# A change to a kernel

A Trainium2 kernel in raw Bass. Each change is traced through the code before it is run; then its result is given, and at the end why.

## The inputs

From the reference program:

~~~python
D_MODEL = 1024
BATCH = 1
SEQ = 128
DEPTH = 2
DEC_BATCH = 1
DEC_SEQ = 512
PAST_LEN = 128
GRID_W = 64
N_EVEN = (DEPTH + 1) // 2
N_ODD = DEPTH // 2
NA_HEADS = 8
NA_HEAD_DIM = 64
NA_ROWS = 8
NA_COLS = 16
MLA_HEADS = 8
MLA_Q_RANK = 384
MLA_KV_RANK = 256
MLA_NOPE_DIM = 64
MLA_ROPE_DIM = 32
MLA_V_DIM = 64
RET_HEADS = 4
RET_DK = D_MODEL // RET_HEADS
RET_DV = 2 * D_MODEL // RET_HEADS
RET_CHUNK = 128
FFN_DIM = ((8 * D_MODEL // 3 + 127) // 128) * 128
N_MOD = 9
Q_BLOCK = 128
ROPE_BASE = 10000.0
EPS = 1e-6
NA_WIDTH = NA_HEADS * NA_HEAD_DIM
MLA_OUT = MLA_HEADS * MLA_V_DIM
EVEN_IN = 3 * NA_WIDTH + MLA_Q_RANK + MLA_KV_RANK + MLA_ROPE_DIM
RET_IN = 2 * RET_HEADS * RET_DK + 3 * RET_HEADS * RET_DV
kernel_name = 'hybrid_diffusion_na_mla_retention_step'
_drawn_inputs = setup_inputs
def setup_inputs(seed: int = 0) -> dict:
    key = jax.random.key(seed)
    ks = iter(jax.random.split(key, 32))
    f32 = jnp.float32
    D = D_MODEL
    def nrm(shape, scale):
        return jax.random.normal(next(ks), shape, f32) * scale
    base_decay = jnp.log(1.0 - 2.0 ** (-5.0 - jnp.arange(RET_HEADS, dtype=f32)))
    return {
        'x_prompt': nrm((BATCH, SEQ, D), 1.0),
        'x_sample': nrm((DEC_BATCH, DEC_SEQ, D), 1.0),
        'c': nrm((DEC_BATCH, D), 1.0),
        'cache_na_k': nrm((DEC_BATCH, N_EVEN, PAST_LEN, NA_HEADS, NA_HEAD_DIM), 1.0),
        'cache_na_v': nrm((DEC_BATCH, N_EVEN, PAST_LEN, NA_HEADS, NA_HEAD_DIM), 1.0),
        'cache_mla_ckv': nrm((DEC_BATCH, N_EVEN, PAST_LEN, MLA_KV_RANK), 1.0),
        'cache_mla_krope': nrm((DEC_BATCH, N_EVEN, PAST_LEN, MLA_ROPE_DIM), 1.0),
        'state_ret': nrm((DEC_BATCH, N_ODD, 2, RET_HEADS, RET_DK, RET_DV), 0.5),
        'c_ctx': nrm((D,), 1.0),
        'norm_g': 1.0 + nrm((DEPTH, 3, D), 0.05),
        'ada_w': nrm((DEPTH, D, N_MOD * D), 0.5 * D ** -0.5),
        'ada_b': nrm((DEPTH, N_MOD * D), 0.02),
        'ffn_w13': nrm((DEPTH, 2, D, 2 * FFN_DIM), D ** -0.5),
        'ffn_w2': nrm((DEPTH, 2, FFN_DIM, D), FFN_DIM ** -0.5),
        'mix_w_in': nrm((N_EVEN, D, EVEN_IN), D ** -0.5),
        'mla_q_norm': 1.0 + nrm((N_EVEN, MLA_Q_RANK), 0.05),
        'mla_kv_norm': 1.0 + nrm((N_EVEN, MLA_KV_RANK), 0.05),
        'mla_w_uq': nrm((N_EVEN, MLA_Q_RANK, MLA_HEADS * (MLA_NOPE_DIM + MLA_ROPE_DIM)), MLA_Q_RANK ** -0.5),
        'mla_w_ukv': nrm((N_EVEN, MLA_KV_RANK, MLA_HEADS * (MLA_NOPE_DIM + MLA_V_DIM)), MLA_KV_RANK ** -0.5),
        'na_rpb': nrm((N_EVEN, NA_HEADS, 2 * NA_ROWS - 1, 2 * NA_COLS - 1), 0.05),
        'mix_w_out': nrm((N_EVEN, NA_WIDTH + MLA_OUT, D), (NA_WIDTH + MLA_OUT) ** -0.5),
        'ret_w_in': nrm((N_ODD, D, RET_IN), D ** -0.5),
        'ret_log_decay': base_decay[None, None, :] * (1.0 + nrm((N_ODD, 2, RET_HEADS), 0.1)),
        'ret_w_out': nrm((N_ODD, RET_HEADS * RET_DV, D), (RET_HEADS * RET_DV) ** -0.5),
        'final_norm_g': 1.0 + nrm((D,), 0.05),
    }
def setup_inputs(seed=0):
    import zlib
    import numpy as np
    out = dict(_drawn_inputs(seed))
    spreads = {}
    factors = {'cache_na_k': 3.336,
     'cache_mla_ckv': 6.46,
     'cache_mla_krope': 8.0,
     'mla_q_norm': 8.0,
     'na_rpb': 64.0}
    for name, (base, spread) in spreads.items():
        noise = np.random.default_rng([zlib.crc32(name.encode()), seed]).standard_normal(out[name].shape)
        drawn = base * np.exp(spread * noise) if base else spread * noise
        out[name] = __import__('jax').numpy.asarray(drawn.astype(out[name].dtype))
    for name, factor in factors.items():
        out[name] = (out[name] * factor).astype(out[name].dtype)
    return out
~~~

## The kernel

This version passes the check below. Parts that the changes do not touch are left out, as marked.

~~~python
import math
from contextlib import ExitStack
import numpy as np
import concourse.bass as bass
from concourse import mybir
D = 1024
P = 128
KD = D // P
NCTX, NLAT, PAST = 128, 512, 128
T = NCTX + NLAT
HT = T // 2
NT = T // P
# ... lines 13 to 16 left out
RH, DK, DV = 4, 256, 512
F = 2816
FT = F // P
ROUNDS = (6, 6, 6, 4)
LAST = len(ROUNDS) - 1
NMOD = 9
EPS = 1e-6
RING = 4
LEAD = 2
BW = 1024
F0 = [sum(ROUNDS[:r]) for r in range(len(ROUNDS))]
PER = [BW // (nf * P) for nf in ROUNDS]
RB = [2 * F0[r] + sum(KD // per for per in PER[:r]) for r in range(len(ROUNDS))]
FFN_BLOCKS = 2 * FT + sum(KD // per for per in PER)
CLASSIC = (4, 2, 2, 2)
T_PAIR = (1, 0, 0, 0)
EM_BLOCKS = 31
# ... lines 34 to 41 left out
ADA_FFN = [sum(ADA_UP[q]) + ADA_GATE[q] + sum(ADA_DN[q]) for q in range(4)]
# ... lines 43 to 45 left out
FFN_AT = [0, FFN_BLOCKS + EM_BLOCKS, 2 * FFN_BLOCKS + EM_BLOCKS,
          3 * FFN_BLOCKS + EM_BLOCKS + RH * RET_HEAD_BLOCKS]
EM_AT = FFN_BLOCKS
RET_AT = 3 * FFN_BLOCKS + EM_BLOCKS
# ... lines 50 to 56 stand in the diff
NA_WINDOW = {1: (0, 192), 2: (64, 256), 3: (192, 256), 4: (320, 192)}
NA_CHUNKS = {1: [(0, 0), (64, 6), (192, 4)], 2: [(0, 1), (128, 2), (256, 4)],
# ... lines 59 to 66 left out
class Head:
    def __init__(self, hd):
        self.qk = RET_AT + (16 + RET_HEAD_BLOCKS * (hd - 1) if hd else 0)
# ... lines 70 to 86 stand in the diff
    return 0 if k == 0 else 1 + (k - 1) % 2
def summed(nn, k, h=0):
    return SQ_ADDS[nn] + (k if k < MH[nn] else k + h * (KD - MH[nn]))
# ... lines 90 to 94 left out
FFN_X = [0, 48, 80, 144]
EM_X, RET_X = 32, 112
def pair_block(q, r, u):
    return FFN_AT[q] + RB[r] + 2 * u
def down_block(q, r, m):
    return FFN_AT[q] + RB[r] + 2 * ROUNDS[r] + m // PER[r]
# ... lines 101 to 106 left out
def seventh(q, f):
    return sum(FT - c for c in CLASSIC[:q]) + f - CLASSIC[q]
def weight_slots(q, shift):
    last_use = {}
    for n in range(FFN_AT[q] - RING, FFN_AT[q]):
        for half in range(2):
            last_use[2 * ((n + shift) % RING) + half] = (n, ("block", n))
    slot, after = {}, {}
    at, turn = 2 * ((FFN_AT[q] + shift) % RING), FFN_AT[NFFN] + 1
# ... lines 116 to 137 left out
    for hd in range(RH):
# ... lines 139 to 160 left out
def build(nc, a):
# ... lines 162 to 164 left out
    with ctx:
# ... lines 166 to 313 left out
        wt_load = [sem(f"wt_load{i}") for i in range(RING)]
        wt_hi, wt_lo = sem("wt_hi"), sem("wt_lo")
        wt_free = sem("wt_free")
# ... lines 317 to 331 left out
        x_h0, dn_half = sem("x_h0"), sem("dn_half")
        n_var, n_pow, n_diag, n_rb = sem("n_var"), sem("n_pow"), sem("n_diag"), sem("n_rb")
# ... lines 334 to 357 left out
        r_rope, r_ev, r_kt, r_ktev = sem("r_rope"), sem("r_ev"), sem("r_kt"), sem("r_ktev")
# ... lines 359 to 367 left out
        SLOTS, AFTER, SHIFT = [], [], [0]
        for q in range(NFFN):
            slot, after, shift = weight_slots(q, SHIFT[-1])
# ... lines 371 to 380 left out
        def done(n):
            return n + RING + 1
        def raw_of(kind, n):
            return raw[:, PLACE[(kind, n)] % RING, :]
        def loaded(engine, kind, n):
            at = PLACE[(kind, n)]
            engine.wait_ge(wt_load[at % RING], 16 * (at // RING + 1))
# ... lines 388 to 401 left out
        def wait_slot(engine, q, key):
            kind, *user = AFTER[q][key]
            if kind == "block":
                engine.wait_ge(wt_free, done(user[0]))
            elif user[1] < 5:
                engine.wait_ge(left_free, 5 * user[0] + user[1] + 1)
            else:
                engine.wait_ge(wt_free, done(user[2] + user[1] - 5))
# ... lines 410 to 445 left out
        def _(sp):
# ... lines 447 to 455 left out
            for i, (kind, n) in enumerate(ORDER):
# ... lines 457 to 463 left out
                if kind == "w":
                    cols = block_cols(n)
                    sp.dma_start(raw[:, i % RING, 0:cols], a["ws"][n][:, 0:cols]).then_inc(wt_load[i % RING], 16)
                else:
                    sp.dma_start(raw[:, i % RING, :], a["ada"][2 * KD + n]).then_inc(wt_load[i % RING], 16)
# ... lines 469 to 474 left out
            sp.wait_ge(r_sxout, 16 * 2 * RH)
        @block.gpsimd
        def _(pool):
            def add_square(nn, k, h):
                pool.wait_ge(sq_done, squared(nn, k, h or 0))
                if summed(nn, k, h or 0) > 1:
                    pool.wait_ge(sq_add, summed(nn, k, h or 0) - 1)
                acc_sq, new_sq = ((tmp_q[:, i, :] if h is None else half_of(tmp_q[:, i, :], h))
                                  for i in (0, sq_slot(k)))
                pool.tensor_tensor(acc_sq, acc_sq, new_sq, ALU.add).then_inc(sq_add, 1)
# ... lines 485 to 488 left out
            def norm_pow(nn):
                if nn:
                    for k in range(1, MH[nn]):
                        add_square(nn, k, None)
                    for k in range(MH[nn], KD):
# ... lines 494 to 503 stand in the diff
                    add_square(nn, KD - 1, 1)
                    if low:
# ... lines 506 to 511 stand in the diff
                pool.wait_ge(h_hi, chunk(nn, h, k))
# ... lines 513 to 534 left out
            pool.wait_ge(wt_free, done(pair_block(0, LAST, ROUNDS[LAST] - 1) + 1))
# ... lines 536 to 579 left out
            for hd in range(RH):
# ... lines 581 to 584 left out
                for i, (t, s, reads, makes) in enumerate(STEPS):
                    g = NSTEP * hd + i
                    if reads:
                        def q_decay(j, tt, ss):
                            if j == 0:
                                pool.wait_ge(r_tab, 4 * hd + 4)
                                pool.wait_ge(r_rope, 4 * hd + 4)
# ... lines 592 to 627 left out
        def _(act):
            def split(n, slot=None):
                if n >= NBLOCKS:
                    return
                loaded(act, "w", n)
                act.wait_ge(wt_free, n + 1)
                act.activation(w2[:, slot_of(n), 0, :], raw_of("w", n), ACT.Copy).then_inc(wt_hi, 1)
# ... lines 635 to 654 left out
            def norm_sq(k, nn, ready, h=None):
                if not nn:
                    act.wait_ge(x_ld[k // 2], 16)
                elif h == 0:
                    act.wait_ge(x_h0, X_H0[nn] + k - MH[nn] + 1)
                else:
                    act.wait_ge(x_upd, ready + k + 1)
                if k >= 3:
                    act.wait_ge(sq_add, summed(nn, k - 2, h or 0))
                elif nn:
# ... lines 665 to 669 left out
            def after_chunk(nn, h, k, ready):
                if nn and h == 0 and k == 2:
# ... lines 672 to 683 stand in the diff
                        if nn in NORM_BEFORE:
                            for c0, c1, st in half_parts(h):
                                ins = act.activation(h_value(h, k)[:, c0 - h * HT:c1 - h * HT], tmp_u[:, k % 4, c0:c1],
                                                     ACT.Identity, bias=mod[:, NMOD * l + 3 * s, k, st:st + 1])
                            ins.then_inc(h_val, 1)
                            act.wait_ge(h_val, 16 * NORM_BEFORE.index(nn) + 8 * h + k + 1)
                            act.activation(half_of(h2[:, k, 0, :], h), h_value(h, k), ACT.Copy).then_inc(h_hi, 1)
                            after_chunk(nn, h, k, ready)
                            continue
                        odd = k % 2
                        for c0, c1, st in half_parts(h):
                            ins = act.activation(tmp_u[:, k % 4, c0:c1] if odd else h2[:, k, 0, c0:c1],
                                                 tmp_u[:, k % 4, c0:c1], ACT.Identity,
                                                 bias=mod[:, NMOD * l + 3 * s, k, st:st + 1])
                        if odd:
                            ins.then_inc(h_sum, 1)
                            act.wait_ge(h_sum, 8 * (nn == 4) + 4 * h + k // 2 + 1)
                            ins = act.activation(half_of(h2[:, k, 0, :], h), half_of(tmp_u[:, k % 4, :], h), ACT.Copy)
                        ins.then_inc(h_hi, 1)
# ... lines 703 to 710 stand in the diff
            def first_result(sg, s):
                act.wait_ge(left_free, 5 * sg + 1)
# ... lines 713 to 718 left out
            def first_pairs(q, r, u):
# ... lines 720 to 726 left out
                elif seven:
# ... lines 728 to 733 left out
                act.wait_ge(wt_free, done(n + 1))
# ... lines 735 to 754 left out
            def seven_products(q, r, u):
# ... lines 756 to 784 left out
                act.wait_ge(wt_free, done(n))
# ... lines 786 to 793 left out
            def ffn(q):
                nn, n0, xb = NORM_AFTER[q], down_block(q, LAST, 0), FFN_X[q] + 8 * LAST
# ... lines 796 to 810 left out
                        for m in range(7):
                            left_high(q, f, n, m)
# ... lines 813 to 826 stand in the diff
            act.activation(sc.rearrange("p k s -> p (k s)"), cc, ACT.Silu).then_inc(sc_done, 1)
            for b in range(4, ADA1, 2):
                act.dma_start(ada1[b // 2], a["ada"][b:b + 2].rearrange("b p c -> p b c")
                              ).then_inc(ada1_load[b // 2], 16)
            for k in range(MH[0]):
                norm_sq(k, 0, 0)
            for h in range(2):
                for k in range(MH[0], KD):
                    norm_sq(k, 0, 0, h)
            for j in range(2):
                act.wait_ge(ada_op, 16 * (j + 1))
                act.activation(acc[0:2, j, :], bank2(j)[0:2, :], ACT.Copy).then_inc(ada_rowc, 1)
                if j == 0:
# ... lines 840 to 846 stand in the diff
            act.wait_ge(h_lo, 16)
# ... lines 848 to 851 left out
            for e in range(13):
                if e:
                    split(n0 + e + LEAD, (n0 + e + LEAD) % RING)
                act.wait_ge(wt_free, done(n0 + e))
                src = pair(EM_PAIR[e])
# ... lines 857 to 873 left out
            for j in range(5):
                split(n0 + 13 + j + LEAD, (n0 + 13 + j + LEAD) % RING)
            act.wait_ge(wt_free, done(n0 + 13))
# ... lines 877 to 921 left out
            def o_part(p, base):
                act.wait_ge(pv_mm, 10 * (base + p) + 10)
                if p == 0:
                    act.wait_ge(wt_free, done(n0 + 21))
# ... lines 926 to 929 left out
            for t in range(len(V_AT)):
                if t < len(V_AT) - 1:
                    act.wait_ge(v_mm, t + 1)
                else:
                    act.wait_ge(wt_free, done(n0 + 17))
# ... lines 935 to 962 left out
            split(n0 + 22 + LEAD, (n0 + 22 + LEAD) % RING)
            for t in range(6):
                if t < 5:
                    act.wait_ge(vb_mm, t + 1)
                else:
                    act.wait_ge(wt_free, done(n0 + 22))
                act.activation(va[:, t, :], ps[:, 2 + t, :], ACT.Copy).then_inc(vb_ev, 1)
            for p in range(4):
                n = n0 + 23 + p
                split(n + LEAD, (n + LEAD) % RING)
# ... lines 973 to 976 left out
                act.wait_ge(wt_free, done(n))
# ... lines 978 to 987 left out
            pt_evac(2 * NU - 1)
# ... lines 989 to 1001 stand in the diff
            act.wait_ge(st_mm, 10)
# ... lines 1003 to 1007 left out
            def lead(n):
                split(n + LEAD, (n + LEAD) % RING)
            def begin(hd):
                if hd:
                    lead(HEADS[hd].qk)
                lead(HEADS[hd].qk + 1)
# ... lines 1014 to 1018 left out
                for s in range(2):
                    c = s * RH + hd
                    act.activation(rtab[:, s, :], rcon[:, s, :], ACT.Exp, scale=lgn[:, c:c + 1]).then_inc(r_tab, 1)
                for s in range(2):
                    c = s * RH + hd
# ... lines 1024 to 1026 left out
                lead(HEADS[hd].qk + 2)
                lead(HEADS[hd].qk + 3)
            begin(0)
            for hd in range(RH):
                H = HEADS[hd]
                for u in range(4):
                    lead(H.v + u)
                act.wait_ge(wt_free, done(H.v + 3))
                for t in range(NT):
                    act.activation(rv[:, t, :], ps[:, H.banks[t], :], ACT.Copy).then_inc(r_ev, 1)
                act.wait_ge(r_tab, 4 * hd + 4)
                for s in range(2):
                    for u in range(4):
                        lead((H.gb if s else H.gf) + u)
                        for t in RET_KT[u] if s == 0 else ():
                            act.wait_ge(r_kt, NT * hd + t + 1)
                            for d in range(2):
                                ins = act.activation(rkt[:, d, t, :], ps[:, 5 + t % 3, 0:DK], ACT.Copy,
                                                     scale=kdec[:, d * RH + hd:d * RH + hd + 1])
                            ins.then_inc(r_ktev, 1)
                    act.wait_ge(wt_free, done((H.gb if s else H.gf) + 3))
                    for t in range(NT):
                        act.activation(rg[:, s, t, :], ps[:, (5 + t) % 8 if s else H.banks[t], :], ACT.Silu
# ... lines 1050 to 1060 left out
                if hd + 1 < RH:
                    begin(hd + 1)
                act.wait_ge(r_yc, hd + 1)
                act.activation(g2[:, 0:4, 0, 0:NCTX], ps[:, 0, :].rearrange("p (j t) -> p j t", j=4), ACT.Copy)
                for j in range(4):
# ... lines 1066 to 1078 stand in the diff
        @block.vector
        def _(dve):
# ... lines 1081 to 1085 left out
            def split(n):
                if n < NBLOCKS:
                    dve.wait_ge(wt_hi, n + 1)
                    slot, cols = slot_of(n), block_cols(n)
                    dve.tensor_tensor(w2[:, slot, 1, 0:cols], raw_of("w", n)[:, 0:cols],
                                      w2[:, slot, 0, 0:cols].bitcast(fp32), ALU.subtract).then_inc(wt_lo, 1)
# ... lines 1092 to 1126 left out
            def half_diag(nn, h):
                dve.wait_ge(n_pow, 2 * nn + h + 1)
                dve.tensor_tensor(hdiag[0:ST], ident[0:ST, 0:ST].rearrange("p (o c) -> p o c", o=1)
                                  .to_broadcast([ST, NS, ST]),
                                  nrs[0:ST, NS * h:NS * h + NS].rearrange("p (t o) -> p t o", o=1)
                                  .to_broadcast([ST, NS, ST]), ALU.mult).then_inc(n_diag, 1)
# ... lines 1133 to 1137 left out
            def half_lines(nn, h, l, s, after):
                xn = x_cols if nn < 2 else x
                dve.wait_ge(n_rb, 2 * nn + h + 1)
                for k in range(KD + 2):
                    if k < KD:
                        if k >= 4 and nn in NORM_BEFORE:
                            dve.wait_ge(h_val, 16 * NORM_BEFORE.index(nn) + 8 * h + k - 3)
                        elif k >= 4:
                            low_done(dve, nn, h, k - 4)
                        for c0, c1, st in half_parts(h):
                            ins = dve.scalar_tensor_tensor(tmp_u[:, k % 4, c0:c1], xn[:, k, c0:c1], amul[:, k, st:st + 1],
                                                           pair(2)[:, c0:c1], ALU.mult, ALU.mult)
                        ins.then_inc(n_u, 1)
                    if k >= 2 and k % 2 == 0:
                        dve.wait_ge(h_hi, chunk(nn, h, k - 2))
                        if nn in NORM_BEFORE:
                            ins = dve.tensor_tensor(half_of(h2[:, k - 2, 1, :], h), h_value(h, k - 2),
                                                    half_of(h2[:, k - 2, 0, :], h).bitcast(fp32), ALU.subtract)
                        for c0, c1, st in half_parts(h) if nn not in NORM_BEFORE else ():
                            ins = dve.scalar_tensor_tensor(h2[:, k - 2, 1, c0:c1], tmp_u[:, (k - 2) % 4, c0:c1],
                                                           mod[:, NMOD * l + 3 * s, k - 2, st:st + 1],
                                                           h2[:, k - 2, 0, c0:c1].bitcast(fp32), ALU.add, ALU.subtract)
                        ins.then_inc(h_lo, 1)
                    if k in after:
                        after[k]()
            def half_out(h, after):
                dve.wait_ge(n_rb, 12 + h + 1)
                for k in range(KD):
# ... lines 1166 to 1168 left out
                    if k in after:
                        after[k]()
            def add_half(m, h, pr, g, count):
                xn = x_cols if count <= EM_X else x
                if count > 8:
                    dve.wait_ge(x_upd, count - 8)
                for c0, c1, st in half_parts(h):
# ... lines 1176 to 1191 stand in the diff
                    dve.wait_ge(x_upd, count - 8)
                for part, st in ((ctx_of, 0), (lat_of, 1)):
# ... lines 1194 to 1310 left out
            def seven_products(q, r, u):
# ... lines 1312 to 1318 left out
                def first_half_out(f, n, s):
                    dve.wait_ge(wt_free, done(n + 1))
# ... lines 1321 to 1383 left out
            def ffn(q, l, s):
                nn, n0, xb = NORM_AFTER[q], down_block(q, LAST, 0), FFN_X[q] + 8 * LAST
                for r, nf in enumerate(ROUNDS):
# ... lines 1387 to 1398 left out
                    for m in range(KD):
                        d = down_block(q, r, m)
                        dve.wait_ge(wt_free, done(d))
# ... lines 1402 to 1404 left out
                        elif nxt[1] < CLASSIC[q]:
                            if m < 6:
                                split(nxt[2] + m - 4)
                        elif m == 4:
                            left_low(*nxt, 0)
                            left_first_sum(*nxt)
                        elif m == 5:
# ... lines 1412 to 1415 left out
                        elif m == 6:
# ... lines 1417 to 1422 left out
                        ada_blocks(int(m < ADA_DN[q][r]))
# ... lines 1424 to 1446 stand in the diff
            NORM_LS = [(0, 1), (1, 0), (1, 1)]
            def last_projection(nn, n0, out_at, g, xb, l, s):
# ... lines 1449 to 1469 stand in the diff
            for k in range(1, MH[0]):
# ... lines 1471 to 1474 left out
            for h in range(2):
                for k in range(MH[0], KD):
# ... lines 1477 to 1492 left out
            half_lines(0, 0, 0, 0, {1: shift_out})
            half_lines(0, 1, 0, 0, {3: lambda: split(2)})
# ... lines 1495 to 1520 left out
            dve.wait_ge(wt_free, done(n0 + 13))
# ... lines 1522 to 1596 left out
            for j in range(4):
                split(n0 + 18 + j + LEAD)
                dve.wait_ge(wt_free, done(n0 + 18 + j))
# ... lines 1600 to 1635 left out
            def rotate(dst, e, scaled, count, pr):
# ... lines 1637 to 1652 left out
                dve.tensor_tensor(lat_of(dst), lat_of(dst), rtmp, ALU.add
                                  ).then_inc(r_rope, 1)
                dve.wait_ge(r_rope, count)
            def query_key(hd, e):
# ... lines 1657 to 1659 left out
                dve.wait_ge(wt_free, done(n))
# ... lines 1661 to 1665 left out
            for hd in range(RH):
                H = HEADS[hd]
# ... lines 1668 to 1734 left out
                for j in range(4):
                    n = H.out + j
                    split(n + LEAD)
                    dve.wait_ge(wt_free, done(n))
# ... lines 1739 to 1742 left out
        def _(pe):
            def have(n, i=None):
                pe.wait_ge(wt_lo, n + 1 if i is None else i * RING + (n + 1))
            def ch_tile(n, pr, rhs, cols=P, kts=KD, base=0, width=HT, start_wait=None, free=True):
                slot = slot_of(n)
                for k in range(kts):
                    if start_wait:
                        start_wait(k)
                    for wi, ri in ((0, 0), (0, 1), (1, 0)):
                        for half in range(2):
                            at = base + k * cols
                            mm = pe.matmul(pair_half(pr, half, width),
                                           w2[:, slot, wi, at:at + cols], rhs(k, ri)[:, half * width:(half + 1) * width],
                                           start=(k == 0 and wi == 0 and ri == 0),
                                           stop=(k == kts - 1 and wi == 1))
                if free:
                    mm.then_inc(wt_free, 1)
                return mm
            def ch_tiles(ns, prs, h_wait):
                for k in range(KD):
                    h_wait(k)
                    for n, pr in zip(ns, prs):
# ... lines 1765 to 1770 left out
                        if k == KD - 1:
                            mm.then_inc(wt_free, 1)
            def of_h(k, ri):
# ... lines 1774 to 1788 left out
            def half_rb(nn, h):
                pe.wait_ge(n_diag, 2 * nn + h + 1)
                pe.matmul(pair_half(2, h), ones[0:ST, :], hdiag[0:ST].rearrange("p t c -> p (t c)"),
                          start=True, stop=True).then_inc(n_rb, 1)
            def halves(ns, prs, nn):
                for h in range(2):
# ... lines 1795 to 1801 stand in the diff
                            for wi, ri in ((0, 0), (0, 1), (1, 0)):
                                mm = pe.matmul(pair_half(pr, h), w2[:, slot_of(n), wi, k * P:(k + 1) * P],
                                               half_of(h2[:, k, ri, :], h), start=(k == 0 and wi == 0 and ri == 0),
                                               stop=(k == KD - 1 and wi == 1))
                            if h and k == KD - 1:
                                mm.then_inc(wt_free, 1)
# ... lines 1808 to 1820 left out
            def seven_products(q, r, u):
                f, n, s = F0[r] + u, pair_block(q, r, u), u % 2
                sg, first = seventh(q, f), f == CLASSIC[q]
                def multiply(m, bank, rhs, start):
                    if m < 5:
                        pe.wait_ge(left_lo, 5 * sg + m + 1)
                    else:
                        have(n + m - 5)
# ... lines 1829 to 1835 left out
                    mm.then_inc(left_free if m < 5 else wt_free, 1)
# ... lines 1837 to 1864 left out
            def first_two(q, r):
                nf = ROUNDS[r]
                pe.wait_ge(up_free, FT * q + F0[r] + nf + 1)
                for m in range(2):
                    have(down_block(q, r, m))
                    down_part(q, r, m, m, 0, nf - 1)
            def ffn(q, nn):
                for r, nf in enumerate(ROUNDS):
                    for u in range(nf):
# ... lines 1874 to 1881 left out
                        if f == 0:
                            halves((n, n + 1), (0, 1), nn)
# ... lines 1884 to 1888 left out
                    for m in range(KD):
                        have(down_block(q, r, m))
                        if m >= 4:
                            pe.wait_ge(x_upd, FFN_X[q] + 8 * r + m - 3)
                        down_part(q, r, m, m % 4, nf - 1 if m < 2 else 0, nf).then_inc(wt_free, 1)
                nn, n0, xb, nf = NORM_AFTER[q], down_block(q, LAST, 0), FFN_X[q] + 8 * LAST, ROUNDS[LAST]
                for m in range(MH[nn]):
                    have(n0 + m // 2)
# ... lines 1897 to 1917 stand in the diff
                if q == 3:
                    half_sum(6, 1)
                    half_rb(6, 1)
            NORM_AFTER = [1, 3, 4, 6]
# ... lines 1922 to 1945 left out
            half_rb(0, 1)
# ... lines 1947 to 1955 stand in the diff
                ch_tile(n0 + e, EM_PAIR[e], of_h)
                j = e - 6
# ... lines 1958 to 1966 left out
            def tok_tiles(n_first, blocks, src, ktot, tiles, bank_of, wait_of, ones_tile=tok_tile, after=None,
                          tile_done=None):
                for u in range(blocks):
                    n = n_first + u
                    have(n)
# ... lines 1972 to 1982 left out
                    mm.then_inc(wt_free, 1)
# ... lines 1984 to 2069 left out
            tok_tiles(n0 + 14, 4, of_h, KD, range(len(V_AT)), lambda t: V_BANK[t], v_wait,
# ... lines 2071 to 2073 left out
            def out_proj(n, xb, lag, lo, pairs=None, before_last_pair=None):
                for j in range(4):
                    have(n + j)
                    for v in range(2):
                        m = 2 * j + v
                        if m >= lag:
                            pe.wait_ge(x_upd, xb + m - lag + 1)
                        if m == 3 and before_last_pair is not None:
                            before_last_pair()
                        pr = pairs[m % lag] if pairs is not None else (m + 1) % lag
                        mm = ch_tile(n + j, pr, of_g, kts=4, base=v * 4 * P, free=False, start_wait=(
                            lambda k: pe.wait_ge(o_lo, lo + k + 1)) if m == 0 else None)
                    mm.then_inc(wt_free, 1)
            def last_out_proj(n, xb, lo, nn):
                for m in range(MH[nn]):
                    j, v = divmod(m, 2)
                    have(n + j)
                    if m >= 3:
# ... lines 2092 to 2113 stand in the diff
            out_proj(n0 + 18, EM_X, 4, 0)
            def ckv_tile(ap, t):
# ... lines 2116 to 2118 left out
            tok_tiles(n0 + 22, 1, lambda k, ri: ckv2[:, k, ri, :], 2, range(6), lambda t: 2 + t,
                      lambda t: pe.wait_ge(x_upd, EM_X + 5 + t // 2), ckv_tile, None, vb_mm)
            pe.wait_ge(c_lo, 5)
            for p in range(4):
                n = n0 + 23 + p
                have(n)
                for c in range(3 * p, 3 * p + 3):
                    if c == 0:
                        pe.wait_ge(x_upd, EM_X + 8)
                    elif c < 4:
# ... lines 2129 to 2136 left out
                    if c % 3 < 2:
                        ch_tile(n, c % 4, lambda k, ri: cq2[:, k, ri, :], kts=3, base=c % 3 * 3 * P, free=False
                                ).then_inc(mp_mm, 1)
                    else:
                        ch_tile(n, c % 4, lambda k, ri: ckv2[:, k, ri, :], kts=2, base=6 * P, width=(PAST + T) // 2)
# ... lines 2142 to 2145 left out
                        score_mm(NU, False)
            attend(NU, 2 * NU, False)
# ... lines 2148 to 2163 stand in the diff
                def transposed_keys(t):
                    pe.wait_ge(r_rope, 4 * hd + 4)
# ... lines 2166 to 2180 left out
                def between(u):
                    for t in RET_KT[u]:
                        transposed_keys(t)
                    for t in RET_AT_TILES[u]:
                        chunk_scores(t)
                tok_tiles(H.gf, 4, of_h, KD, range(NT), lambda t: H.banks[t],
                          lambda t: pe.wait_ge(r_ev, 15 * hd + t + 1), after=between)
                def gb_wait(t):
                    if t < 3:
                        pe.wait_ge(r_atev, NT * (hd + 1))
                    else:
                        pe.wait_ge(r_ev, 15 * hd + 5 + H.banks.index((5 + t) % 8) + 1)
                tok_tiles(H.gb, 4, of_h, KD, range(NT), lambda t: (5 + t) % 8, gb_wait)
# ... lines 2194 to 2227 left out
                def next_query_key(e):
# ... lines 2229 to 2231 left out
                    if e == 3:
                        pe.wait_ge(r_rope, 4 * (hd + 1) + 3)
                    ch_tile(HEADS[hd + 1].qk + e, HEADS[hd + 1].pairs[e], of_h)
                last = hd == RH - 1
                if not last:
                    for e in range(3):
                        next_query_key(e)
                    pe.wait_ge(r_rope, 4 * (hd + 1) + 2)
# ... lines 2240 to 2248 left out
                if not last:
                    next_query_key(3)
                    out_proj(H.out, RET_X + 8 * hd, 4, 8 + 4 * hd, RET_PAIRS,
                             lambda: pe.wait_ge(r_rope, 4 * (hd + 1) + 4))
# ... lines 2253 to 2422 left out
~~~

## The check

Each version is built for the chip and then run in the instruction-level simulator with its race detector on. The run must end, and the outputs must be finite and agree with the reference within bounds. A version can fail by a data race, a semaphore race, a deadlock, NaN or inf, wrong values, a read of memory that it has not written, or a refusal by the build. The simulator fills memory that was never written with NaN and refuses most reads of bytes that still belong to an earlier tile. The race detector takes semaphore waits and drains, with what follows from them, as order. Queue order serves between TensorE's matmuls and transposes, except in the row-tile case below; on another engine it does not order a compute instruction's write after an earlier compute instruction's read, whatever the distance. It also counts as data races, when nothing orders them, two engines on one PSUM bank and 32-partition quadrant, reads included; two matmuls from different row tiles of one tiling mode into one bank and quadrant; and two Pool instructions in which different Q7 cores both read or both write the same 16 partitions, the cores being counted from each operand's start partition. A wait on an engine's compute instruction covers its earlier compute instructions. Most reads of SBUF or PSUM bytes last written under another tensor's name are refused, padding included.

## Change 1, to the kernel above

~~~diff
--- before.py
+++ after.py
@@ -50,7 +50,7 @@
 NBLOCKS = 4 * FFN_BLOCKS + EM_BLOCKS + RH * RET_HEAD_BLOCKS
 NFFN = len(FFN_AT)
 FFN_AT.append(NBLOCKS)
-EM_PAIR = [0, 1, 2, 3, 0] + [(e - 4) % 3 for e in range(5, 14)]
+EM_PAIR = [0, 1, 3, 2, 0] + [(e - 4) % 3 for e in range(5, 14)]
 V_BANK = [2, 3, 4, 5, 6, 7]
 V_AT = [0, NCTX, NCTX + 64, NCTX + 192, NCTX + 320, NCTX + 384]
 V_OF = [None, 0, 1, 2, 3, 5]
@@ -70,17 +70,16 @@
         self.v = self.qk + (8 if hd else 4)
         self.gf, self.gb = self.v + 4, self.v + 8
         self.out = RET_AT + 16 + RET_HEAD_BLOCKS * hd + (4 if hd < RH - 1 else 0)
-        self.pairs = [0, 2, 1, 1] if hd else [0, 1, 2, 3]
+        self.pairs = [0, 2, 1, 1] if hd else [0, 1, 3, 2]
         self.banks = [0, 1, 4, 2, 3] if hd else [0, 1, 2, 3, 4]
 HEADS = [Head(hd) for hd in range(RH)]
-MH = [5, 4, 4, 4, 4, 4, 4]
+MH = [5, 3, 3, 3, 3, 3, 3]
 ST = 80
 NS = HT // ST
 SQ_DONE = [sum(MH[n] + 2 * (KD - MH[n]) for n in range(nn)) for nn in range(8)]
 SQ_ADDS = [sum(MH[n] - 1 + 2 * (KD - MH[n]) for n in range(nn)) for nn in range(8)]
 X_H0 = [0] + [sum(KD - MH[n] for n in range(1, nn)) for nn in range(1, 8)]
-DN = [0] + [sum((KD - MH[n]) * (1 if MH[n] == 5 else 2) - (0 if MH[n] == 5 else 2) for n in range(1, nn))
-            for nn in range(1, 8)]
+DN = [0] + [sum(KD - MH[n] + 3 for n in range(1, nn)) for nn in range(1, 8)]
 def squared(nn, k, h=0):
     return SQ_DONE[nn] + (k + 1 if k < MH[nn] else MH[nn] + k - MH[nn] + 1 + h * (KD - MH[nn]))
 def sq_slot(k):
@@ -494,10 +493,13 @@
                         add_square(nn, k, 0)
                 else:
                     pool.wait_ge(const_ld, 144)
+                if nn:
+                    add_square(nn, MH[nn], 1)
                 half_pow(nn, 0)
                 if nn:
                     low = nn < KD - 2
-                    for k in range(MH[nn], KD - 1):
+                    pool.wait_ge(n_diag, 2 * nn + 1)
+                    for k in range(MH[nn] + 1, KD - 1):
                         add_square(nn, k, 1)
                     if low:
                         low_part(nn, 0, 1)
@@ -506,6 +508,7 @@
                         low_part(nn, 0, 3)
                 half_pow(nn, 1)
                 if nn and low:
+                    pool.wait_ge(n_diag, 2 * nn + 2)
                     for h, k in ((0, 5), (0, 7), (1, 1), (1, 3), (1, 5), (1, 7)):
                         low_part(nn, h, k)
             def low_part(nn, h, k):
@@ -672,12 +675,13 @@
                     norm_sq(KD - 1, nn, ready, 1)
                 if not nn and h and k == 0:
                     split(2)
-            def norm_tail(nn, ready, l, s, between, early=lambda: None):
+            def norm_tail(nn, ready, l, s, second=lambda: None, third=lambda: None):
                 if nn:
+                    second()
                     for k in range(MH[nn], KD - 1):
                         norm_sq(k, nn, ready, 1)
-                        if k == MH[nn]:
-                            between()
+                        if k == 4:
+                            third()
                 for h in range(2):
                     for k in range(KD if l is not None else 0):
                         act.wait_ge(n_u, chunk(nn, h, k))
@@ -703,8 +707,6 @@
                         after_chunk(nn, h, k, ready)
                     if nn and l is None and h == 0:
                         norm_sq(KD - 1, nn, ready, 1)
-                    if nn and h == 0:
-                        early()
             def row_silu(row, count):
                 act.wait_ge(crow_ld, 16 * count)
                 act.activation(row, row, ACT.Silu).then_inc(crow_done, 1)
@@ -813,14 +815,14 @@
                 if q == 0:
                     row_silu(crow_em, 2)
                 for j in range(4):
-                    if j >= 2:
+                    if j == 2:
                         split(n0 + j + LEAD)
                     if j:
                         for m in (2 * j - 2, 2 * j - 1):
                             norm_sq(m, nn, xb, 0 if m >= MH[nn] else None)
                 for m in (6, 7):
                     norm_sq(m, nn, xb, 0)
-                norm_tail(nn, xb, *NORM_LS[q], lambda: None, lambda: split(n0 + 4 + LEAD))
+                norm_tail(nn, xb, *NORM_LS[q], lambda: split(n0 + 3 + LEAD), lambda: split(n0 + 4 + LEAD))
             NORM_LS = [(0, 1), (1, 0), (1, 1), (None, None)]
             NORM_AFTER = [1, 3, 4, 6]
             act.wait_ge(cc_ld, 16)
@@ -840,7 +842,7 @@
                     split(0, 0)
                     split(1, 1)
             act.wait_ge(ada_ev, 2)
-            norm_tail(0, 0, 0, 0, None)
+            norm_tail(0, 0, 0, 0)
             ffn(0)
             n0 = EM_AT
             act.wait_ge(st_mm, 4)
@@ -989,13 +991,14 @@
             o_part(3, 4)
             for j in range(4):
                 n = n0 + 27 + j
-                split(n + LEAD, (n + LEAD) % RING)
+                if j < 3:
+                    split(n + LEAD, (n + LEAD) % RING)
                 if j >= 1:
                     for m in (2 * j - 2, 2 * j - 1):
                         norm_sq(m, 2, EM_X + 8, 0 if m >= MH[2] else None)
             for m in (6, 7):
                 norm_sq(m, 2, EM_X + 8, 0)
-            norm_tail(2, EM_X + 8, 0, 2, lambda: None,
+            norm_tail(2, EM_X + 8, 0, 2, lambda: split(FFN_AT[1] + 1, (FFN_AT[1] + 1) % RING),
                       lambda: split(FFN_AT[1] + LEAD, (FFN_AT[1] + LEAD) % RING))
             ffn(1)
             ffn(2)
@@ -1066,13 +1069,14 @@
                     act.wait_ge(r_yt, 4 * hd + j + 1)
                     act.activation(lat_of(g2[:, j, 0, :]), ps[:, 4 + j, :], ACT.Copy).then_inc(o_hi, 1)
                 for j in range(4):
-                    lead(H.out + j)
+                    if hd < RH - 1 or j < 3:
+                        lead(H.out + j)
                     if hd == RH - 1 and j >= 1:
                         for m in (2 * j - 2, 2 * j - 1):
                             norm_sq(m, 5, RET_X + 8 * hd, 0 if m >= MH[5] else None)
             for m in (6, 7):
                 norm_sq(m, 5, RET_X + 8 * (RH - 1), 0)
-            norm_tail(5, RET_X + 8 * (RH - 1), 1, 2, lambda: None,
+            norm_tail(5, RET_X + 8 * (RH - 1), 1, 2, lambda: split(FFN_AT[3] + 1, (FFN_AT[3] + 1) % RING),
                       lambda: split(FFN_AT[3] + LEAD, (FFN_AT[3] + LEAD) % RING))
             act.wait_ge(r_sxout, 16 * 2 * RH)
             ffn(3)
@@ -1176,16 +1180,17 @@
                     ins = dve.scalar_tensor_tensor(xn[:, m, c0:c1], pair(pr)[:, c0:c1], g[:, m, st:st + 1],
                                                    xn[:, m, c0:c1], ALU.mult, ALU.add)
                 ins.then_inc(x_upd if h else x_h0, 1)
-            def norm_tail(nn, add1, between, lines, early):
-                add1(MH[nn])
-                if MH[nn] == 4:
-                    add1(5)
+            def norm_tail(nn, add1, second, lines, third):
+                add1(3)
+                second()
+                add1(4)
+                add1(5)
                 half_var(nn, 0)
-                between()
+                third()
                 half_diag(nn, 0)
                 add1(6)
                 lines(0, {2: lambda: add1(KD - 1), 5: lambda: half_var(nn, 1), 7: lambda: half_diag(nn, 1)})
-                lines(1, {3: early})
+                lines(1, {})
             def add_to_x(m, pr, g, count):
                 xn = x_cols if count <= EM_X else x
                 if count > 8:
@@ -1424,23 +1429,26 @@
                 if q < 3:
                     norm_scale(*NORM_LS[q])
                 for j in range(4):
-                    if j >= 2:
+                    if j == 2:
                         split(n0 + j + LEAD)
                     for m in (2 * j, 2 * j + 1):
                         if m < MH[nn]:
-                            dve.wait_ge(wt_free, done(n0 + j))
+                            if m == 2:
+                                dve.wait_ge(dn_half, DN[nn] + 1)
+                            else:
+                                dve.wait_ge(wt_free, done(n0 + j))
                             add_to_x(m, m % 3, gate, xb + m + 1)
                             ada_blocks(int(m < ADA_DN[q][LAST]))
                         else:
-                            dve.wait_ge(dn_half, DN[nn] + m - MH[nn] + 1)
+                            dve.wait_ge(dn_half, DN[nn] + m - MH[nn] + 2)
                             add_half(m, 0, m % 3, gate, xb + m + 1)
                 def add1(m):
                     if m % 2:
                         dve.wait_ge(wt_free, done(n0 + m // 2))
                     else:
-                        dve.wait_ge(dn_half, DN[nn] + KD - MH[nn] + m // 2 - 1)
+                        dve.wait_ge(dn_half, DN[nn] + KD - MH[nn] + m // 2)
                     add_half(m, 1, m % 3, gate, xb + m + 1)
-                norm_tail(nn, add1, lambda: None,
+                norm_tail(nn, add1, lambda: split(n0 + 3 + LEAD),
                           half_out if q == 3 else lambda h, after: half_lines(nn, h, *NORM_LS[q], after),
                           lambda: split(n0 + 4 + LEAD))
             NORM_AFTER = [1, 3, 4, 6]
@@ -1449,21 +1457,25 @@
                 norm_scale(l, s)
                 for j in range(4):
                     n = out_at + j
-                    split(n + LEAD)
+                    if j < 3:
+                        split(n + LEAD)
                     for m in (2 * j, 2 * j + 1):
                         if m < MH[nn]:
-                            dve.wait_ge(wt_free, done(n))
+                            if m == 2:
+                                dve.wait_ge(dn_half, DN[nn] + 1)
+                            else:
+                                dve.wait_ge(wt_free, done(n))
                             add_to_x(m, (m + 1) % 3, g, xb + m + 1)
                         else:
-                            dve.wait_ge(dn_half, DN[nn] + m - MH[nn] + 1)
+                            dve.wait_ge(dn_half, DN[nn] + m - MH[nn] + 2)
                             add_half(m, 0, (m + 1) % 3, g, xb + m + 1)
                 def add1(m):
                     if m % 2:
                         dve.wait_ge(wt_free, done(out_at + m // 2))
                     else:
-                        dve.wait_ge(dn_half, DN[nn] + KD - MH[nn] + m // 2 - 1)
+                        dve.wait_ge(dn_half, DN[nn] + KD - MH[nn] + m // 2)
                     add_half(m, 1, (m + 1) % 3, g, xb + m + 1)
-                norm_tail(nn, add1, lambda: None, lambda h, after: half_lines(nn, h, l, s, after),
+                norm_tail(nn, add1, lambda: split(out_at + 3 + LEAD), lambda h, after: half_lines(nn, h, l, s, after),
                           lambda: split(out_at + 4 + LEAD))
             for c, s in enumerate([wt_free] * RING + [up_free] * 2 + [g_lo] * 2):
                 dve.memset(rinv[:, c:c + 1] if c < 4 else rsum[:, c - 4:c - 3], 0.0).then_inc(s, 1)
@@ -1795,7 +1807,7 @@
                     for k in range(KD):
                         if nn and h == 0 and k == 3:
                             half_sum(nn, 1)
-                        if nn and h == 0 and k == KD - 1:
+                        if nn and h == 0 and k == KD - len(ns):
                             half_rb(nn, 1)
                         low_done(pe, nn, h, k)
                         for n, pr in zip(ns, prs):
@@ -1897,21 +1909,21 @@
                     if m >= 3:
                         pe.wait_ge(x_upd, xb + m - 2)
                     mm = down_part(q, LAST, m, m % 3, nf - 1 if m < 2 else 0, nf)
-                    if m % 2:
-                        mm.then_inc(wt_free, 1)
+                    if m:
+                        mm.then_inc(wt_free if m % 2 else dn_half, 1)
                 for h in range(2):
                     for m in range(MH[nn], KD):
                         if h == 0:
                             have(n0 + m // 2)
-                            if m < KD - 1:
+                            if m < MH[nn] + 3:
                                 pe.wait_ge(x_upd, xb + m - 2)
                             else:
-                                pe.wait_ge(x_h0, X_H0[nn] + 1)
-                        elif m == KD - 1:
+                                pe.wait_ge(x_h0, X_H0[nn] + m - 2 - MH[nn])
+                        elif m >= MH[nn] + 3:
                             pe.wait_ge(x_upd, xb + m - 2)
                         mm = down_part(q, LAST, m, m % 3, 0, nf, h, h + 1)
                         mm.then_inc(wt_free if h and m % 2 else dn_half, 1)
-                        if h and m == MH[nn] + 1:
+                        if h and m == 5:
                             half_sum(nn, 0)
                         elif h and m == KD - 2:
                             half_rb(nn, 0)
@@ -1947,9 +1959,9 @@
             row_to_columns(1)
             ffn(0, 0)
             n0 = EM_AT
-            have(n0 + 1)
-            halves((n0, n0 + 1), (0, 1), 1)
-            for e in range(2, 14):
+            have(n0 + 2)
+            halves((n0, n0 + 1, n0 + 2), EM_PAIR[0:3], 1)
+            for e in range(3, 14):
                 if e >= 4:
                     pe.wait_ge(em_ev, max(f for f in range(e) if EM_PAIR[f] == EM_PAIR[e]) + 1)
                 have(n0 + e)
@@ -2092,22 +2104,22 @@
                         pe.wait_ge(x_upd, xb + m - 2)
                     mm = ch_tile(n + j, (m + 1) % 3, of_g, kts=4, base=v * 4 * P, free=False, start_wait=(
                         lambda k: pe.wait_ge(o_lo, lo + k + 1)) if m == 0 else None)
-                    if v:
-                        mm.then_inc(wt_free, 1)
+                    if m:
+                        mm.then_inc(wt_free if v else dn_half, 1)
                 for h in range(2):
                     for m in range(MH[nn], KD):
                         j, v = divmod(m, 2)
                         if h == 0:
                             have(n + j)
-                            if m < KD - 1:
+                            if m < MH[nn] + 3:
                                 pe.wait_ge(x_upd, xb + m - 2)
                             else:
-                                pe.wait_ge(x_h0, X_H0[nn] + 1)
-                        elif m == KD - 1:
+                                pe.wait_ge(x_h0, X_H0[nn] + m - 2 - MH[nn])
+                        elif m >= MH[nn] + 3:
                             pe.wait_ge(x_upd, xb + m - 2)
                         mm = half_tile(slot_of(n + j), (m + 1) % 3, of_g, h, 4, v * 4 * P)
                         mm.then_inc(wt_free if h and v else dn_half, 1)
-                        if h and m == MH[nn] + 1:
+                        if h and m == 5:
                             half_sum(nn, 0)
                         elif h and m == KD - 2:
                             half_rb(nn, 0)
@@ -2148,16 +2160,15 @@
             last_out_proj(n0 + 27, EM_X + 8, 4, 2)
             ffn(1, 2)
             ffn(2, 3)
-            have(HEADS[0].qk + 1)
-            halves((HEADS[0].qk, HEADS[0].qk + 1), (0, 1), 4)
-            for e in range(2, 4):
-                have(HEADS[0].qk + e)
-                ch_tile(HEADS[0].qk + e, e, of_h)
+            have(HEADS[0].qk + 2)
+            halves([HEADS[0].qk + e for e in range(3)], HEADS[0].pairs[0:3], 4)
+            have(HEADS[0].qk + 3)
+            ch_tile(HEADS[0].qk + 3, HEADS[0].pairs[3], of_h)
             for hd in range(RH):
                 H = HEADS[hd]
                 def v_wait(t):
                     if hd == 0:
-                        pe.wait_ge(r_rope, t // 2 + 1)
+                        pe.wait_ge(r_rope, (1, 1, 2, 2, 4)[t])
                     else:
                         pe.wait_ge(x_upd, RET_X + 8 * (hd - 1) + (5, 5, 6, 8, 8)[t])
                 tok_tiles(H.v, 4, of_h, KD, range(NT), lambda t: H.banks[t], v_wait)
~~~

### Trace

1. Hunks in order.
- `EM_PAIR` swaps entries 2 and 3 (PSUM pairs 3, 2).
- Head 0 `pairs` becomes [0,1,3,2]; `MH` goes 4→3 for nn≥1; `DN` gets a new formula.
- Pool: `add_square(nn, MH[nn], 1)` moves before `half_pow(nn,0)`; two `n_diag` waits are added.
- ACT and DVE `norm_tail`: callbacks `second`, `third`; splits of blocks +5 and +6 move.
- DVE: new `dn_half` thresholds; `add1(3..5)` before `half_var`.
- PE `halves`: `half_rb(nn,1)` at `KD - len(ns)`.
- PE down/out projections: m=2 signals `dn_half`, half tiles start at m=3.
- EM and RET: three blocks in `halves`; new `v_wait` table.

2. `dn_half`. PE: `if m: mm.then_inc(wt_free if m % 2 else dn_half, 1)` gives one at m=2. Then h=0 m=3..7 gives five, and h=1 even m=4,6 gives two. Total 8 = `KD - MH[n] + 3`. DVE waits: m=2 at DN+1; m=3 h0 at DN+3-3+2=DN+2; m=7 at DN+6; `add1(4)` at DN+8-3+2=DN+7; `add1(6)` at DN+8. All exact. `add1(3)` waits `done(n0+1)`, incremented at h=1, m=3; blocks are freed in order 0,1,2,3.

3. Can a half tile overwrite a bank not yet read? Down pair is m%3. h=0: m=3 waits xb+1, 4 waits xb+2, 5 waits xb+3 (the full tiles 0,1,2). m=6 waits `X_H0[nn] + m - 2 - MH[nn]` = +1 (half 0 of m=3), m=7 +2. h=1: m=3,4,5 reuse upper halves of tiles already awaited; m=6 waits xb+4 (`add1(3)`), m=7 xb+5 (`add1(4)`). The out projection uses (m+1)%3 with the same distance of three. Its m=7 h=0 sits in pair 2 half 0, which `half_rb(nn,0)` rewrites; `n_diag` follows the DVE add of m=7 half 0, with later DVE reads of that half absent. Ordered.

4. Square counts. ACT order is 0,1,2, then h0 3..7 (eight), then h1 3..7. `squared(nn,3,1)` = 3+1+5 = 9, right. Pool adds: 1,2 | h0 3..7 | h1 3 | 4..6 | 7 = 12, matching `MH-1+2(KD-MH)`. Slots: h1 k=3 overwrites slot 1's upper half, last read by add 1, and waits `summed(1)`=1. h1 k=5 waits 3+5=8, which is the add of h1 k=3; k=6 waits 9; k=7 waits 10. Right.

5. Does the new tail cycle? ACT after h0 of m=7: split(n0+5) needs wt_free of n0+1, PE h=1 m=3, which needs only xb+1. DVE: `add1(3)`, split(n0+5) needing that `wt_hi`, `add1(4)`, `add1(5)`, `half_var(0)`, split(n0+6). ACT's `third` comes after norm_sq(4,1), needing x_upd xb+5 from `add1(4)`, and frees on PE h=1 m=5, before PE reaches `half_rb(nn,0)`. PE m=6 h=1 needs `add1(3)`. `half_sum(nn,0)` stands after m=5 as before. Pool needs square h1 k=3, issued before `third`, then `half_pow(0)`, then `half_diag(0)`. Pool's wait `2 * nn + 1` is met by that diag. No loop.

6. ACT norm_sq(5,1) waits sq_add 8, added before Pool's wait: fine. norm_sq(6,1) waits 9, Pool's add of 4, after `half_diag(0)`; DVE reaches that once ACT has done `third` at k=4. `add1(6)` follows. Fine.

7. Second half. DVE `half_lines(0)`: half_var(1) after k=5, half_diag(1) after k=7. u(7) waits low 3 (for nn in `NORM_BEFORE`, the `h_val` of chunk 3), and Pool issues low(0,3) before `half_pow(1)`. half_var(1) needs PE's half_sum at k=3, behind lows 0,1,2; DVE makes low 2 at its k=4. PE `half_rb(nn,1)` now stands at k=5 (three blocks) or 6 (two). It waits for half_diag(1), needing nothing from PE past k=3. Pool's `n_diag` 2nn+2 wait precedes low(0,5), which half_diag(1) does not need. For nn=6, `low` is false and PE issues half_sum(6,1), half_rb(6,1) explicitly; ACT's square of 7 follows `add1(7)`. The split past `NBLOCKS` returns on both engines.

8. Splits. Out-projection callers drop j=3, which was out_at+5 = FFN_AT+1; `second` restores it on both engines, and `third` is FFN_AT+2. In `ffn`, j=2, second, third give +4,+5,+6. `have(n0 + 2)` at EM is down block +6, already split by `third`. `have(HEADS[0].qk + 2)` likewise; qk+3 comes from `begin(0)`'s `lead(qk+1)`. ACT e=1 splits n0+3 behind its e=0 wait for n0 freed; `halves` needs only n0 to n0+2, so holding three slots closes no loop.

9. EM banks. `halves` writes pairs 0,1,3 while pair 2 holds the broadcast. e=3 takes pair 2 after `halves` has waited low of h=1, k=7, so DVE has read the broadcast. e=6 takes pair 2: f=3, em_ev≥4; e=4 and 5 wait 1 and 2. Pair 3 is drained one evacuation sooner, so an unseen later wait of 4 would still cover it.

10. Does `half_sum(nn,1)` share a bank with pair 3 half 0? It is issued inside the h=0 accumulation at k=3. In the Trainium skill's PSUM page, a first matmul clears the accumulate bits of its whole bank in the written quadrants, so bank 6 would spoil the sum. Bank 7 would be idle until h=1, whose first low follows half_var(1). `half_sum` lies in left-out lines; it stays open.

11. RET: V banks 0,1 need rope 1; 2,3 rope 2; bank 4 is pair 2, now e=3, rope 4: `(1, 1, 2, 2, 4)`. The e=3 product precedes on PE, and its DVE rotation needs splits whose slots qk and qk+1 are free. Key transposes on banks 5..7 wait rope 4 already.

12. `ada_blocks(int(m < ADA_DN[q][LAST]))` runs only for m<MH, now three times. If a left-out `ADA_DN` entry is 4, one block is lost and later waits starve. The table is left out; open.

13. Weighing: every printed count, bank and wait agrees. The riskiest new access is pair 3 in `halves` beside half_sum; next the ada count. The access whose closure is visible is m=6 half 0, closed by `pe.wait_ge(x_h0, X_H0[nn] + m - 2 - MH[nn])`. The forecast is a pass, with a small residue on the unseen lines.

Verdict before the run: it passes the check (chance of passing: 80 in 100).

### Result

The version passed the check. It also gave the right result on a Trainium2 chip.

## Why change 1 passed

A near version deadlocked:

~~~text
DeadlockException: Deadlock detected!
simulate(): machine quiescent with 29 timeline(s) still parked — deadlock:
  core 0 I-1533: parked on SemWait { wait: SyncWait { sync_type: semaphore, id: 138, ant_name: Some("sq_done"), wait_mode: sem_ge_imm, wait_value: Some(14), wait_reg: None }, receive_overhead_ns: 8 }
  core 0 I-18914: parked on SemWait { wait: SyncWait { sync_type: semaphore, id: 137, ant_name: Some("x_upd"), wait_mode: sem_ge_imm, wait_value: Some(27), wait_reg: None }, receive_overhead_ns: 29 }
[cut]
~~~

From that version to this one (the hunks that bear on the fault; 2 others are left out):

~~~diff
--- before.py
+++ after.py
@@ -80,5 +80,5 @@
 SQ_ADDS = [sum(MH[n] - 1 + 2 * (KD - MH[n]) for n in range(nn)) for nn in range(8)]
 X_H0 = [0] + [sum(KD - MH[n] for n in range(1, nn)) for nn in range(1, 8)]
-DN = [0] + [sum(KD - MH[n] + 2 for n in range(1, nn)) for nn in range(1, 8)]
+DN = [0] + [sum(KD - MH[n] + 3 for n in range(1, nn)) for nn in range(1, 8)]
 def squared(nn, k, h=0):
     return SQ_DONE[nn] + (k + 1 if k < MH[nn] else MH[nn] + k - MH[nn] + 1 + h * (KD - MH[nn]))
@@ -1434,9 +1434,12 @@
                     for m in (2 * j, 2 * j + 1):
                         if m < MH[nn]:
-                            dve.wait_ge(wt_free, done(n0 + j))
+                            if m == 2:
+                                dve.wait_ge(dn_half, DN[nn] + 1)
+                            else:
+                                dve.wait_ge(wt_free, done(n0 + j))
                             add_to_x(m, m % 3, gate, xb + m + 1)
                             ada_blocks(int(m < ADA_DN[q][LAST]))
                         else:
-                            dve.wait_ge(dn_half, DN[nn] + m - MH[nn] + 1)
+                            dve.wait_ge(dn_half, DN[nn] + m - MH[nn] + 2)
                             add_half(m, 0, m % 3, gate, xb + m + 1)
                 def add1(m):
@@ -1459,8 +1462,11 @@
                     for m in (2 * j, 2 * j + 1):
                         if m < MH[nn]:
-                            dve.wait_ge(wt_free, done(n))
+                            if m == 2:
+                                dve.wait_ge(dn_half, DN[nn] + 1)
+                            else:
+                                dve.wait_ge(wt_free, done(n))
                             add_to_x(m, (m + 1) % 3, g, xb + m + 1)
                         else:
-                            dve.wait_ge(dn_half, DN[nn] + m - MH[nn] + 1)
+                            dve.wait_ge(dn_half, DN[nn] + m - MH[nn] + 2)
                             add_half(m, 0, (m + 1) % 3, g, xb + m + 1)
                 def add1(m):
@@ -1904,6 +1910,6 @@
                         pe.wait_ge(x_upd, xb + m - 2)
                     mm = down_part(q, LAST, m, m % 3, nf - 1 if m < 2 else 0, nf)
-                    if m % 2:
-                        mm.then_inc(wt_free, 1)
+                    if m:
+                        mm.then_inc(wt_free if m % 2 else dn_half, 1)
                 for h in range(2):
                     for m in range(MH[nn], KD):
@@ -2099,6 +2105,6 @@
                     mm = ch_tile(n + j, (m + 1) % 3, of_g, kts=4, base=v * 4 * P, free=False, start_wait=(
                         lambda k: pe.wait_ge(o_lo, lo + k + 1)) if m == 0 else None)
-                    if v:
-                        mm.then_inc(wt_free, 1)
+                    if m:
+                        mm.then_inc(wt_free if v else dn_half, 1)
                 for h in range(2):
                     for m in range(MH[nn], KD):
~~~

The easiest break is chunk m=2. With `MH` at 3 it is the last full tile and the first half of block `n0 + 1`; that block's `wt_free` now comes only from the m=3 tile of h=1.

In the near version DVE's add of m=2 waits `done(n0 + j)` with j=1. PE must first pass h=0, m=5, which waits `xb + m - 2` = xb+3, the count that this same add raises. PE and DVE hold each other.

The message fits at q=0: xb = 0+8·3 = 24, so `x_upd` 27 is xb+3. PE waits for it at m=5, and so does ACT in `norm_sq(2, ...)`; the message does not say which is I-18914. `sq_done` 14 is `squared(1, 2)` = 11+3, likely Pool waiting for the square of m=2.

This version signals at m=2 itself, `mm.then_inc(wt_free if m % 2 else dn_half, 1)`, and DVE takes `dve.wait_ge(dn_half, DN[nn] + 1)`. Each norm then has 1+5+2 = 8 increments, which the `+ 3` in `DN` matches; `m - MH[nn] + 2` shifts the half tiles. The out projection carries the same pair of lines; its deadlock without them is not run. The rule comes from the code: a wait must not need an increment queued behind an instruction that the waiter releases only after that wait.

The trace in hindsight. The forecast was right. Step 2 decided it: m=2 at DN+1, m=3 at DN+2, m=7 at DN+6, `add1(4)` at DN+7, `add1(6)` at DN+8, total 8, all recounted as right. Step 3 gives xb+3 for m=5, but no step joins the two into the cycle that the m=2 signal breaks. Step 5 is false in "PE h=1 m=3, which needs only xb+1": that tile has no wait of its own, and PE's queue reaches it only after xb+3 and `X_H0[nn]` + 2. Both come before `second`, so its conclusion stands. Steps 10 and 12 rested on left-out lines, the bank of `half_sum` and `ADA_DN`; the pass settles both for this version. Step 13 ranked pair 3 as riskiest, not m=2.

To carry over. When a change moves the boundary between full and half tiles into the middle of a weight block, check for each consumer that the increment it waits on is issued before any producer instruction that waits for something the consumer does only after that wait, and recount the semaphore's total per round.
